# A change to a kernel

A Trainium2 kernel in Tile. Each change is traced through the code before it is run; then its result is given, and at the end why.

## The inputs

From the reference program:

~~~python
D_MODEL = 1024
BATCH = 1
SEQ = 512
DEPTH = 2
HEAD_DIM = 64
FOX_HEADS = 6
DIFF_HEADS = 4
DIFF_QK_DIM = 32
DIFF_V_DIM = 64
DSA_HEADS = 6
DSA_KV_DIM = 64
IDX_HEADS = 4
IDX_DIM = 64
DSA_TOPK = 256
ROPE_THETA = 500000.0
ROPE_FRACTION = 4
Q_BLOCK = 128
NORM_EPS = 1e-6
FFN_HIDDEN = -(-8 * D_MODEL // (3 * 256)) * 256
MIX_WIDTH = FOX_HEADS * HEAD_DIM + DIFF_HEADS * DIFF_V_DIM + DSA_HEADS * HEAD_DIM
SPLIT_SIZES = (
    FOX_HEADS * HEAD_DIM,
    FOX_HEADS * HEAD_DIM,
    FOX_HEADS * HEAD_DIM,
    FOX_HEADS,
    DIFF_HEADS * 2 * DIFF_QK_DIM,
    DIFF_HEADS * 2 * DIFF_QK_DIM,
    DIFF_HEADS * DIFF_V_DIM,
    DSA_HEADS * HEAD_DIM,
    DSA_KV_DIM,
    DSA_KV_DIM,
    IDX_HEADS * IDX_DIM,
    IDX_DIM,
    IDX_HEADS,
)
IN_WIDTH = sum(SPLIT_SIZES)
DEPTH_2 = 1
CHUNK = 64
LEFT_CHUNKS = 8
BAND = LEFT_CHUNKS + 1
ATTN_HEADS = 8
D_ATTN = ATTN_HEADS * HEAD_DIM
MAX_REL = 256
REL_FUTURE = CHUNK - 1
N_REL = REL_FUTURE + MAX_REL + 1
N_BRANCH = 2
def setup_inputs(seed=0):
    out = dict(first_inputs(seed))
    for name, value in second_inputs(seed + 1).items():
        if name != "x":
            out[name + "_2"] = value
    return out
def setup_inputs(seed=0):
    import zlib
    import numpy as np
    out = dict(_drawn_inputs(seed))
    spreads = {}
    factors = {'fox_qn': 5.565,
     'fox_kn': 5.888,
     'diff_qn': 3.655,
     'diff_kn': 3.068,
     'diff_subln': 3.412,
     'dsa_qn': 8.0,
     'dsa_kn': 5.714,
     'mix_norm_gain_2': 3.372,
     'b_gate_2': 5.967,
     'q_gain_2': 8.0,
     'k_gain_2': 8.0,
     'rel_bias_2': 3.531,
     'ssm_lambda_re_2': 64.0,
     'ssm_lambda_im_2': 3.157,
     'ssm_b_re_2': 3.153,
     'ssm_b_im_2': 3.804,
     'ssm_c_re_2': 3.437,
     'ssm_c_im_2': 3.564,
     'b_glu_2': 26.963,
     'group_bias_2': 35.522,
     'expert_bias_2': 36.451,
     'ffn_norm_gain_2': 5.537}
    for name, (base, spread) in spreads.items():
        noise = np.random.default_rng([zlib.crc32(name.encode()), seed]).standard_normal(out[name].shape)
        drawn = base * np.exp(spread * noise) if base else spread * noise
        out[name] = __import__('jax').numpy.asarray(drawn.astype(out[name].dtype))
    for name, factor in factors.items():
        out[name] = (out[name] * factor).astype(out[name].dtype)
    return out
~~~

## The kernel

This version passes the check below. Parts that the changes do not touch are left out, as marked.

~~~python
import math
from contextlib import ExitStack
from itertools import cycle
import numpy as np
import concourse.bass as bass
import concourse.tile as tile
from concourse import mybir
from concourse._compat import with_exitstack
from concourse.masks import make_identity
F32 = mybir.dt.float32
F32R = mybir.dt.float32r
BF16 = mybir.dt.bfloat16
F16 = mybir.dt.float16
I32 = mybir.dt.int32
AF = mybir.ActivationFunctionType
ALU = mybir.AluOpType
AX = mybir.AxisListType
PSUM = bass.MemoryType.PSUM
DRAM = bass.MemoryType.DRAM
P = 128
S = 512
D = 1024
NT = S // P
KD = D // P
EPS = 1e-6
NEG = -1e30
PSCALE = 2.0 ** 15
FFN = 2816
DEPTH = 2
MASKED = -1e38
TAKEN = -3e38
ATT_BUFS = 3
PRE = 16
MORE = 3
FQ, FK, FV, FF = 0, 384, 768, 1152
DQ, DK, DV = 1158, 1414, 1670
SQ, SK, SV = 1926, 2310, 2374
IQ, IK, IW = 2438, 2694, 2758
class Net:
    def __init__(self, ctx, tc, a):
        self.ctx, self.tc, self.nc, self.a = ctx, tc, tc.nc, a
        pool = lambda name, **k: ctx.enter_context(tc.tile_pool(name=name, **k))
        self.const = pool("const", bufs=1)
        self.ring = pool("ring", bufs=3)
        self.hp = pool("hp", bufs=2)
        self.psa = pool("psa", bufs=4, space=PSUM)
        self.psb = pool("psb", bufs=4, space=PSUM)
        self.dram = pool("dram", bufs=1, space=DRAM)
        self.tiny = pool("tiny", bufs=4)
        self.low = self.nc.vector
        self.raws = self.lows = self.rings = None
        self.turn = 0
        self.constants()
    def acc(self):
        return self.psa.tile([P, 512], F32, tag="acc", name="acc")
    def sm(self):
        return self.psb.tile([P, 512], F32, tag="sm", name="sm")
    def constants(self):
        nc, c = self.nc, self.const
        self.ident = c.tile([P, P], F32, name="ident")
        make_identity(nc, self.ident)
        self.identb = c.tile([P, P], BF16, name="identb")
        nc.vector.tensor_copy(self.identb, self.ident)
        tri = c.tile([P, P], F32, name="tri")
        nc.gpsimd.memset(tri, 0.0)
        nc.gpsimd.affine_select(out=tri, in_=tri, compare_op=ALU.is_ge, fill=-NEG, base=0, pattern=[[-1, P]], channel_multiplier=1)
        self.trib = c.tile([P, P], BF16, name="trib")
        nc.vector.tensor_copy(self.trib, tri)
        self.upto = c.tile([P, S], F32, name="upto")
        nc.gpsimd.memset(self.upto, 1.0)
        nc.gpsimd.affine_select(out=self.upto, in_=self.upto, compare_op=ALU.is_ge, fill=0.0, base=0, pattern=[[1, S]], channel_multiplier=-1)
        self.nhalf = c.tile([P, 64], F32, name="nhalf")
        nc.vector.memset(self.nhalf, -0.5)
        self.rope = c.tile([P, NT, 24], F32, name="rope")
        nc.sync.dma_start(out=self.rope, in_=self.a["rope"].rearrange("(t p) c -> p t c", p=P))
    def rsqrt(self, out, in_, scale):
        n = in_.free_size()
        t = self.tiny.tile([P, n], F32, tag="rs", name="rs")
        self.nc.vector.tensor_scalar(t, in_, scale, EPS, op0=ALU.mult, op1=ALU.add)
        self.nc.gpsimd.tensor_tensor(out=out, in0=t, in1=self.nhalf[:, :n], op=ALU.pow)
    def bcast_row(self, pool, src, n, name, tag=None):
        t = pool.tile([P, n], F32, name=name, tag=tag or name)
        self.nc.sync.dma_start(out=t, in_=src.partition_broadcast(P))
        return t
    def unit(self, parts, a, b):
        nc, n = self.nc, a * b
        raw = (self.raws or self.ring).tile([P, n], F32, tag="raw", name="raw")
        rv = raw.rearrange("p (a b) -> p a b", a=a)
        for dst, src in parts:
            nc.sync.dma_start(out=dst(rv), in_=src)
        ring = next(self.rings) if self.rings else self.ring
        hi = ring.tile([P, n], F32R, tag="hi", name="hi")
        lo = ring.tile([P, n], F32R, tag="lo", name="lo")
        nc.scalar.copy(hi, raw)
        low = next(self.lows) if self.lows else self.low
        low.tensor_tensor(out=lo, in0=raw, in1=hi.bitcast(F32), op=ALU.subtract)
        return hi.rearrange("p (a b) -> p a b", a=a), lo.rearrange("p (a b) -> p a b", a=a)
    def rows(self, w, r0, nr, c0, nc_):
        a = nr // P
        src = w[r0:r0 + nr, c0:c0 + nc_].rearrange("(k p) n -> p k n", p=P)
        return self.unit([(lambda v: v, src)], a, nc_)
    def mm3(self, out, l, r, start, stop):
        nc = self.nc
        nc.tensor.matmul(out, l[0], r[0], start=start, stop=False)
        nc.tensor.matmul(out, l[0], r[1], start=False, stop=False)
        nc.tensor.matmul(out, l[1], r[0], start=False, stop=stop)
    def big(self):
        return self.hp.tile([P, NT, D], F32, tag="big", name="big", bufs=1)
    def new_T(self):
        hi = [self.hp.tile([P, 4, S], F32R, tag="Th", name="Th") for _ in range(2)]
        lo = [self.hp.tile([P, 4, S], F32R, tag="Tl", name="Tl") for _ in range(2)]
        return hi, lo
    @staticmethod
    def Tk(T, k, sl=slice(None)):
        return T[0][k // 4][:, k % 4, sl], T[1][k // 4][:, k % 4, sl]
    def put_T(self, T, src, tb, g):
        nc = self.nc
        ps = self.sm()
        for c in range(4):
            nc.tensor.transpose(ps[:, c * P:(c + 1) * P], src[:, (4 * g + c) * P:(4 * g + c + 1) * P], self.ident)
        pv = ps.rearrange("p (c t) -> p c t", c=4)
        t = slice(tb * P, (tb + 1) * P)
        nc.scalar.copy(T[0][g][:, :, t], pv)
        nc.vector.tensor_sub(T[1][g][:, :, t], pv, T[0][g][:, :, t].bitcast(F32))
    def norm_T(self, x, gain, keep=None):
# ... lines 126 to 129 left out
        T = self.new_T()
        for tb in range(NT):
            h = h2 = big[:, 1 + tb % 3, :]
            ss = self.tiny.tile([P, 1], F32, tag="ss", name="ss")
            nc.scalar.activation(h, x[tb], AF.Square, accum_out=ss)
            r = self.tiny.tile([P, 1], F32, tag="r", name="r")
# ... lines 136 to 142 left out
    def project(self, T, w, c0, n):
        acc = [self.acc() for _ in range(NT)]
        for k2 in range(KD // 2):
            hi, lo = self.rows(w, k2 * 256, 256, c0, n)
            for kk in range(2):
                k = 2 * k2 + kk
                for tb in range(NT):
                    self.mm3(acc[tb][:, :n], self.Tk(T, k, slice(tb * P, (tb + 1) * P)), (hi[:, kk, :], lo[:, kk, :]), k == 0, k == KD - 1)
        return acc
    def qk_norm(self, acc, c0, H, d, gB, dst, name):
        nc, n = self.nc, H * d
        ss = self.tiny.tile([P, NT * H], F32, tag=f"ss{H}", name="ssq", bufs=2)
        for tb in range(NT):
            src = acc[tb][:, c0:c0 + n].rearrange("p (h d) -> p h d", h=H)
            sq = self.tmp.tile([P, n], F32, tag="sq", name="sq")
            nc.scalar.activation(sq, acc[tb][:, c0:c0 + n], AF.Square)
            nc.vector.tensor_mul(dst[:, tb, :].rearrange("p (h d) -> p h d", h=H), src, gB[:, None, :].to_broadcast([P, H, d]))
            nc.vector.tensor_reduce(ss[:, tb * H:(tb + 1) * H], sq.rearrange("p (h d) -> p h d", h=H), axis=AX.X, op=ALU.add)
        r = self.vp.tile([P, NT, H], F32, name="r" + name)
        self.rsqrt(r.rearrange("p t h -> p (t h)"), ss, 1.0 / d)
        return r
    def rotate(self, v, H, half, c0):
# ... lines 165 to 169 left out
        t = [self.tmp.tile([P, NT * H * half], F32, tag=f"rt{i}", name=f"rt{i}", bufs=1).rearrange("p (t h d) -> p t h d", t=NT, h=H) for i in range(4)]
# ... lines 171 to 176 left out
    def stack_pair(self, src):
        nc = self.nc
        ps = self.sm()
# ... lines 180 to 182 left out
        for i in range(2):
            T = self.stk.tile([P, S], F32R, tag="q", name="q", bufs=4)
# ... lines 185 to 189 left out
    def stack_dup(self, v, r, dup, d, tag, lows=None):
        nc, n = self.nc, dup * d
        t = self.stk.tile([P, NT, n], F32, tag="dup", name="dup")
# ... lines 193 to 198 left out
        ps = self.sm()
        for tb in range(NT):
            nc.tensor.transpose(ps[:n, tb * P:(tb + 1) * P], t[:, tb, :], self.ident)
        T = self.stk.tile([P, S], F32R, tag=tag, name=tag)
        nc.scalar.copy(T[:n], ps[:n])
        if lows is None:
            T2 = self.stk.tile([P, S], F32R, tag=tag + "l", name=tag + "l")
# ... lines 206 to 210 left out
    def v_parts(self, acc, c0, H, name):
        nc = self.nc
        v1 = self.vp.tile([P, NT, H, 66], BF16, name=name + "1", tag=name + "1", bufs=1)
        v2 = self.vp.tile([P, NT, H, 64], BF16, name=name + "2", tag=name + "2", bufs=1)
        v3 = self.vp.tile([P, NT, H, 64], BF16, name=name + "3", tag=name + "3", bufs=1)
        nc.gpsimd.memset(v1[:, :, :, 64:66], 1.0)
        for tb in range(NT):
            src = acc[tb][:, c0:c0 + H * 64].rearrange("p (h d) -> p h d", h=H)
            nc.scalar.copy(v1[:, tb, :, 0:64], src)
            t = self.tmp.tile([P, H * 64], F32, tag="vt", name="vt").rearrange("p (h d) -> p h d", h=H)
# ... lines 221 to 224 left out
    def attend(self, O, passes, n_k, vs, vh, S_, mask=None, add=None):
        nc = self.nc
        for blocks in ((1, 0), (2,), (3,)):
# ... lines 228 to 230 left out
            for qb in blocks:
# ... lines 232 to 234 left out
                L = (qb + 1) * P
# ... lines 236 to 241 left out
            for qb in blocks:
                L = (qb + 1) * P
                src = sp[:, at[qb]:at[qb] + L]
                m = self.tiny.tile([P, 1], F32, tag="m", name="m", bufs=8)
# ... lines 246 to 248 left out
                else:
                    sa = self.att.tile([P, S], F32, tag="sa", name="sa")[:, :L]
                    nc.vector.tensor_tensor_reduce(out=sa, in0=src, in1=w, scale=1.0, scalar=3e38, op0=ALU.add, op1=ALU.min, accum_out=m)
                    src = sa
                p = ps[qb] = self.att.tile([P, S], F32, tag="p", name="p")[:, :L]
# ... lines 254 to 258 left out
            ph = self.att.tile([P, S], F16, tag="ph", name="ph")
            pl = self.att.tile([P, S], F16, tag="pl", name="pl")
# ... lines 261 to 274 left out
    def staged(n, prepare, body, finish):
        ready = prepare(0)
        for h in range(n):
            ahead = prepare(h + 1) if h + 1 < n else None
            body(h, ready)
            ready = ahead
            if h:
                finish(h - 1)
        finish(n - 1)
    def S_all(self):
        self.turn += 1
        return self.sm() if self.turn % 5 == 0 else self.acc()
    def new_O(self):
        return self.sm()[:, :NT * 66].rearrange("p (t d) -> p t d", t=NT)
    def put_o(self, O, dst, f=None):
        nc = self.nc
        r = self.tiny.tile([P, NT, 1], F32, tag="ri", name="ri")
        nc.vector.reciprocal(r, O[:, :, 64:65])
        if f is not None:
            nc.vector.tensor_scalar(r, r, f, None, op0=ALU.mult)
        nc.vector.tensor_mul(dst, O[:, :, 0:64], r.to_broadcast([P, NT, 64]))
    def log_sigmoid(self, z, n):
        nc = self.nc
        t = lambda i: self.tmp.tile([P, n], F32, tag=f"ls{i}", name=f"ls{i}", bufs=1)
# ... lines 299 to 313 left out
    def mixer(self, x, l):
        nc, a, tc = self.nc, self.a, self.tc
        with ExitStack() as st:
            pool = lambda n, b, **k: st.enter_context(tc.tile_pool(name=f"{n}{l}", bufs=b, **k))
            self.tmp, self.stk, self.vp = pool("tmp", 2), pool("stk", 2), pool("vp", 1)
            xd = a["x"][0] if l == 0 else self.spill_x(x, f"xd{l}")
            T = self.norm_T(x, a["attn_norm"][l])
            self.xs.close()
            self.low = nc.gpsimd
            with tc.tile_pool(name=f"att{l}", bufs=ATT_BUFS, side="right") as self.att:
                OT = self._mixer(T, l, a["w_in"][l])
# ... lines 325 to 327 left out
    def _mixer(self, T, l, w):
# ... lines 329 to 331 left out
        def gain(name, d, f=1.0):
            t = self.bcast_row(one, a[name][l], d, name)
            if f != 1.0:
                nc.vector.tensor_scalar(t, t, f, None, op0=ALU.mult)
            return t
# ... lines 337 to 341 left out
        lam = one.tile([P, 4], F32, name="lam")
        for i in range(2):
            u = self.bcast_row(one, a[f"diff_lq{i + 1}"][l], 32, f"lq{i}")
            v = self.bcast_row(one, a[f"diff_lk{i + 1}"][l], 32, f"lk{i}")
            t = one.tile([P, 32], F32, name=f"lqk{i}")
# ... lines 347 to 353 left out
        sqk = one.tile([P, NT, 7 * 64], F32, name="sqk")
        r_sk = self.qk_norm(acc, 0, 1, 64, g_sk, sqk[:, :, 384:448], "sk")
        sv = self.v_parts(acc, SV - SK, 1, "sv")
        ix = one.tile([P, NT, 5 * 64], F32, name="ix")
        iw = one.tile([P, NT, 4], F32, name="iw")
# ... lines 359 to 365 left out
        for qb in range(1, NT):
            work[qb] = one.tile([P, (qb + 1) * P], F32, name=f"work{qb}")
        for h in range(4):
# ... lines 369 to 371 left out
            for qb in range(1, NT):
                L = (qb + 1) * P
# ... lines 374 to 376 left out
                rl = self.att.tile([P, S], F32, tag="p", name="rl")[:, :L]
# ... lines 378 to 382 left out
        for qb in range(1, NT):
            L = (qb + 1) * P
            nc.gpsimd.affine_select(out=work[qb][:, L - P:L], in_=work[qb][:, L - P:L], compare_op=ALU.is_ge, fill=MASKED, base=0, pattern=[[-1, P]], channel_multiplier=1)
        def topk_rounds(n):
            for _ in range(n):
                for qb in range(1, NT):
                    m8 = self.tiny.tile([P, 8], F32, tag=f"m8{qb}", name="m8", bufs=2)
                    nc.vector.max(m8, work[qb])
                    nc.vector.match_replace(out=work[qb], in_to_replace=m8, in_values=work[qb], imm_value=TAKEN)
        acc = self.project(T, w, DQ, 512)
        dqk = one.tile([P, NT, 512], F32, name="dqk")
# ... lines 394 to 399 left out
        fqk = one.tile([P, NT, 768], F32, name="fqk")
        box = {}
        def scaled(dst, r):
            for tb in range(NT):
                v = dst[:, tb, :].rearrange("p (h d) -> p h d", d=64)
                nc.gpsimd.tensor_tensor(out=v, in0=v, in1=r[:, tb, :, None].to_broadcast([P, 6, 64]), op=ALU.mult)
        def fill_fq():
            acc = self.project(T, w, FQ, 384)
            r = self.qk_norm(acc, 0, 6, 64, g_fq, fqk[:, :, 0:384], "fq")
            scaled(fqk[:, :, 0:384], r)
        def fill_fk():
            acc = self.project(T, w, FK, 384)
            box["rk"] = self.qk_norm(acc, 0, 6, 64, g_fk, fqk[:, :, 384:768], "fk")
        def fill_fv():
            acc = self.project(T, w, FV, 390)
            box["v"] = self.v_parts(acc, 0, 6, "fv")
            z = one.tile([P, NT, 6], F32, name="z")
# ... lines 417 to 422 left out
            crow = one.tile([6, S], F32, name="crow")
            nc.scalar.copy(crow, cp[0:6, :])
            box["c"] = self.dram.tile([6, S], F32, name=f"cd{l}")
            nc.sync.dma_start(out=box["c"], in_=crow)
        def fill_sq():
            acc = self.project(T, w, SQ, 384)
            r = self.qk_norm(acc, 0, 6, 64, g_sq, sqk[:, :, 0:384], "sq")
            self.rotate(sqk.rearrange("p t (h d) -> p t h d", h=7), 7, 8, 0)
            scaled(sqk[:, :, 0:384], r)
        fill = [fill_fq, None, fill_fk, None, fill_fv, None, fill_sq, None]
        o = self.big()
        def out_T(c):
            ps = self.sm()
            for tb in range(NT):
                nc.tensor.transpose(ps[:, tb * P:(tb + 1) * P], o[:, tb, c * P:(c + 1) * P], self.ident)
            hi, lo = self.Tk(box["OT"], c)
            nc.scalar.copy(hi, ps)
            nc.vector.tensor_sub(lo, ps, hi.bitcast(F32))
        od = o[:, :, 384:640].rearrange("p t (h d) -> p t h d", h=4)
        def diff_prep(j):
            q = self.stack_dup(dqv[:, :, j, :], r_dq[:, :, j], 3, 32, "k", (64, 96))
            k = self.stack_dup(dqv[:, :, 8 + j, :], r_dk[:, :, j], 3, 32, "kl", (32, 64))
            return q, k
        def diff_body(j, qk):
            h = j // 2
            O = self.new_O()
# ... lines 449 to 451 left out
            else:
                t = self.tmp.tile([P, NT, 64], F32, tag="dt", name="dt")
# ... lines 454 to 459 left out
        ss = self.tiny.tile([P, NT * 4], F32, tag="ssd", name="ssd", bufs=1)
        for tb in range(NT):
            sq = self.tmp.tile([P, 256], F32, tag="dsq", name="dsq")
            nc.scalar.activation(sq, o[:, tb, 384:640], AF.Square)
            nc.vector.tensor_reduce(ss[:, tb * 4:(tb + 1) * 4], sq.rearrange("p (h d) -> p h d", h=4), axis=AX.X, op=ALU.add)
        r = self.tiny.tile([P, NT * 4], F32, tag="rd", name="rd", bufs=1)
# ... lines 466 to 472 left out
        for qb in range(1, NT):
            sel[qb] = one.tile([P, (qb + 1) * P], BF16, name=f"sel{qb}")
# ... lines 475 to 477 left out
        def prep(h):
# ... lines 479 to 488 left out
            cB = one.tile([P, S], F32, name="cB", tag="cB", bufs=2)
            nc.sync.dma_start(out=cB, in_=box["c"][h].partition_broadcast(P))
            return q, k, cB
        def body(h, ready):
            q, k, cB = ready
            O = self.new_O()
            passes = [(q, k[0]), (q, k[1])]
            if h < 6:
                self.attend(O, passes, P, box["v"], h, self.S_all, mask=self.trib, add=lambda qb: cB[:, 0:(qb + 1) * P])
                self.put_o(O, o[:, :, h * 64:(h + 1) * 64])
            else:
                self.attend(O, passes, P, sv, 0, self.S_all, add=lambda qb: sel[qb])
                self.put_o(O, o[:, :, 256 + h * 64:256 + (h + 1) * 64])
        def finish(h):
            if h == 0:
                out_T(3)
                out_T(4)
            if h % 2:
                out_T(h // 2 if h < 6 else 2 + h // 2)
        self.staged(12, prep, body, finish)
        return box["OT"]
    def out_add(self, x, T, w, order):
        nc = self.nc
        for half in range(2):
            acc = [self.acc() for _ in range(NT)]
            for i, k in enumerate(order):
                hi, lo = self.rows(w, k * P, P, half * 512, 512)
                for tb in range(NT):
                    self.mm3(acc[tb], self.Tk(T, k, slice(tb * P, (tb + 1) * P)), (hi[:, 0, :], lo[:, 0, :]), i == 0, i == len(order) - 1)
            for tb in range(NT):
                xs = x[tb][:, half * 512:(half + 1) * 512]
                nc.vector.tensor_add(xs, xs, acc[tb])
    def ffn(self, x, l, side=iter(())):
        nc, a = self.nc, self.a
        wg, wd = a["w_gate_up"][l], a["w_down"][l]
        T = self.norm_T(x, a["ffn_norm"][l])
        self.low = nc.vector
        with ExitStack() as st:
            hid = st.enter_context(self.tc.tile_pool(name=f"hid{l}", bufs=12))
            tmp = st.enter_context(self.tc.tile_pool(name=f"ft{l}", bufs=2))
            for c0, cn in ((0, 12), (12, 10)):
                hs = []
                for c in range(c0, c0 + cn):
                    pg = []
                    for off in (0, FFN):
                        hi, lo = self.rows(wg, 0, D, off + c * P, P)
                        ps = self.sm()
                        for k in range(KD):
                            xh, xl = self.Tk(T, k)
                            nc.tensor.matmul(ps, hi[:, k, :], xh, start=k == 0, stop=False)
                            nc.tensor.matmul(ps, hi[:, k, :], xl, start=False, stop=False)
                            nc.tensor.matmul(ps, lo[:, k, :], xh, start=False, stop=k == KD - 1)
                        pg.append(ps)
                    g = tmp.tile([P, S], F32, tag="g", name="g")
                    nc.scalar.activation(g, pg[0], AF.Silu)
                    nc.vector.tensor_mul(g, g, pg[1])
                    hh = hid.tile([P, S], F32R, tag="hh", name="hh")
                    hl = hid.tile([P, S], F32R, tag="hl", name="hl")
                    nc.scalar.copy(hh, g)
                    nc.vector.tensor_sub(hl, g, hh.bitcast(F32))
                    hs.append((hh, hl))
                    next(side, None)
                for half in range(2):
                    acc = [self.acc() for _ in range(NT)]
                    for j in range(0, cn, 2):
                        next(side, None)
                        hi, lo = self.rows(wd, (c0 + j) * P, 2 * P, half * 512, 512)
                        for jj in range(2):
                            hh, hl = hs[j + jj]
                            for tb in range(NT):
                                t = slice(tb * P, (tb + 1) * P)
                                self.mm3(acc[tb], (hh[:, t], hl[:, t]), (hi[:, jj, :], lo[:, jj, :]), j + jj == 0, j + jj == cn - 1)
                    for tb in range(NT):
                        xs = x[tb][:, half * 512:(half + 1) * 512]
                        nc.vector.tensor_add(xs, xs, acc[tb])
            for _ in side:
                pass
    def open_x(self, src):
        self.xs = ExitStack()
        xp = self.xs.enter_context(self.tc.tile_pool(name="xp", bufs=1, side="right"))
        x = [xp.tile([P, D], F32, name=f"x{tb}") for tb in range(NT)]
        for tb in range(NT):
            self.nc.sync.dma_start(out=x[tb], in_=src[tb * P:(tb + 1) * P, :])
        return x
    def store_x(self, x, dst):
        for tb in range(NT):
            self.nc.sync.dma_start(out=dst[tb * P:(tb + 1) * P, :], in_=x[tb])
    def spill_x(self, x, name):
        xd = self.dram.tile([S, D], F32, name=name)
        self.store_x(x, xd)
        return xd
def rope_constants():
    def tables(d):
        rot = d // 4
        inv = (np.float32(1.0) / (np.float32(500000.0) ** (np.arange(0, rot, 2, dtype=np.float32) / np.float32(rot)))).astype(np.float32)
        ang = np.arange(S, dtype=np.float32)[:, None] * inv[None, :]
        return np.cos(ang).astype(np.float32), np.sin(ang).astype(np.float32)
    c64, s64 = tables(64)
    c32, s32 = tables(32)
    return np.ascontiguousarray(np.concatenate([c64, s64, c32, s32], axis=1))
NS = 8
NG, GC, NP = 32, 16, 64
Q = 8
NJ = S // Q
REL = 639
def second(self, x):
    nc, a, tc = self.nc, self.a, self.tc
    w = a["w_in_2"][0]
    with ExitStack() as st:
        def pool(stack, name, bufs=1, side="left"):
            return stack.enter_context(tc.tile_pool(name=name, bufs=bufs, side=side))
        xd = self.spill_x(x, "xd2")
        T = self.norm_T(x, a["mix_norm_gain_2"][0])
        self.low = nc.gpsimd
        self.xs.close()
        right = st.enter_context(ExitStack())
        self.vp = qkv = pool(right, "qkv2", side="right")
        with ExitStack() as st2:
# ... lines 607 to 619 left out
            qt = qkv.tile([P, NT, 512], F32, name="qt2")
            kt = qkv.tile([P, NT, 512], F32, name="kt2")
# ... lines 622 to 630 left out
            rr = qkv.tile([8, REL], F32, name="rr", tag="bias", bufs=2)
# ... lines 632 to 635 left out
            rel = self.dram.tile([8, REL], F32, name="rel")
# ... lines 637 to 639 left out
        yS = [(ys.tile([P, S], F32R, name=f"ysh{i}"), ys.tile([P, S], F32R, name=f"ysl{i}")) for i in range(4)]
        bg = ys.tile([P, 16], F32, name="bg")
        with ExitStack() as st2:
            self.sp = pool(st2, "glu", side="right")
            bgt = self.sp.tile([16, P], F32, name="bgt")
# ... lines 645 to 650 left out
        yA = [(ya.tile([P, S], F32R, name=f"yah{i}"), ya.tile([P, S], F32R, name=f"yal{i}")) for i in range(4)]
        big = self.big()
        o = big[:, :, 0:512]
        part = [big[:, n, 512:1024] if n < 4 else ya.tile([P, S], F32, name=f"part{n}") for n in range(KD)]
        gp = pool(mid, "gate", 2)
        wb = a["w_branch_2"][0]
        def branch(br, n, Y, dst):
            hi, lo = self.rows(w, 0, D, 2048 + br * D + n * P, P)
            ps = self.acc()
            for k in range(KD):
                self.mm3w(ps, (hi[:, k, :], lo[:, k, :]), self.Tk(T, k), k == 0, k == KD - 1)
            g = gp.tile([P, S], F32, tag="g", name="g")
            nc.scalar.activation(g, ps, AF.Sigmoid, bias=bg[:, br * KD + n:br * KD + n + 1])
            hi, lo = self.rows(wb, br * 512, 512, n * P, P)
            ps = self.acc()
            for k in range(4):
                self.mm3w(ps, (hi[:, k, :], lo[:, k, :]), Y[k], k == 0, k == 3)
            nc.vector.tensor_mul(dst if dst is not None else g, g, ps)
            return g
        with ExitStack() as st2:
            self.stk = pool(st2, "stk2", 2, side="right")
            self.att = pool(st2, "att2", ATT_BUFS, side="right")
            pair = {}
            def prep(h):
                bias = qkv.tile([P, S], F32, name="bias", tag="bias", bufs=2)
                nc.sync.dma_start(out=bias, in_=bass.AP(tensor=rel.tensor, offset=rel.offset + h * REL, ap=[[1, P], [1, S]]))
                nc.gpsimd.memset(bias[0:64, 0:64], -NEG)
                if h % 2 == 0:
                    pair["q"] = self.stack_pair(lambda tb: qt[:, tb, h * 64:(h + 2) * 64])
                k = self.stack_dup(kt[:, :, h * 64:(h + 1) * 64], r_k[:, :, h], 2, 64, "k")
                return pair["q"][h % 2], k, bias
            def body(h, ready):
                q, k, bias = ready
                O = self.new_O()
                self.attend(O, [(q, k[0]), (q, k[1])], P, vs, h, self.sm if h < 3 else self.S_all, add=lambda qb: bias[:, 0:(qb + 1) * P][:, ::-1])
                self.put_o(O, o[:, :, h * 64:(h + 1) * 64])
                branch(1, h, yS, part[h])
            def finish(h):
                if h % 2:
                    c = h // 2
                    ps = self.sm()
                    for tb in range(NT):
                        nc.tensor.transpose(ps[:, tb * P:(tb + 1) * P], o[:, tb, c * P:(c + 1) * P], self.ident)
                    nc.scalar.copy(yA[c][0], ps)
                    nc.vector.tensor_sub(yA[c][1], ps, yA[c][0].bitcast(F32))
            self.staged(8, prep, body, finish)
        right.close()
        self.low = nc.vector
        x = self.open_x(xd)
        with ExitStack() as st2:
            mg = st2.enter_context(tc.tile_pool(name="merge", bufs=1, side="right"))
            M = [(mg.tile([P, S], F32R, name=f"mh{i}"), mg.tile([P, S], F32R, name=f"ml{i}")) for i in range(KD)]
            for n in range(KD):
                g = branch(0, n, yA, None)
                nc.vector.tensor_add(g, g, part[n])
                nc.scalar.copy(M[n][0], g)
                nc.vector.tensor_sub(M[n][1], g, M[n][0].bitcast(F32))
            mid.close()
            self.pre = self.ctx.enter_context(tc.tile_pool(name="pre", bufs=PRE))
            wo = a["w_out_2"][0]
            for half in range(2):
                acc = [self.acc() for _ in range(NT)]
                for k in range(0, KD, 2):
                    hi, lo = self.rows(wo, k * P, 2 * P, half * 512, 512)
                    for kk in range(2):
                        for tb in range(NT):
                            t = slice(tb * P, (tb + 1) * P)
                            mh, ml = M[k + kk]
                            self.mm3(acc[tb], (mh[:, t], ml[:, t]), (hi[:, kk, :], lo[:, kk, :]), k + kk == 0, k + kk == KD - 1)
                for tb in range(NT):
                    xs = x[tb][:, half * 512:(half + 1) * 512]
                    nc.vector.tensor_add(xs, xs, acc[tb])
    return x
def mm3w(self, out, w, r, start, stop):
    nc = self.nc
    nc.tensor.matmul(out, w[0], r[0], start=start, stop=False)
    nc.tensor.matmul(out, w[0], r[1], start=False, stop=False)
    nc.tensor.matmul(out, w[1], r[0], start=False, stop=stop)
Net.mm3w = mm3w
Net.second = second
WID = NS * (3 * P + 3 * NJ)
def ssm_prepare(self, sp):
    nc, a = self.nc, self.a
    E = nc.vector
    t = lambda sh, name, dt=F32, **k: sp.tile(sh, dt, name=name, **k)
    self.ssm_par = [self.dram.tile([P, WID], F32, name=f"par{i}") for i in range(NG // NS)]
    lamT = t([P, 2, NG], "lamT")
    for i, nm in enumerate(("ssm_lambda_re_2", "ssm_lambda_im_2")):
        ld = t([NG, NP], f"ld{i}")
        nc.sync.dma_start(out=ld, in_=a[nm][0])
        ps = self.sm()
        nc.tensor.transpose(ps[0:NP, 0:NG], ld, self.ident[0:NG, 0:NG])
        for h in range(2):
            nc.scalar.copy(lamT[64 * h:64 * h + 64, i, :], ps[0:NP, 0:NG])
    lre, lim = lamT[:, 0, :], lamT[:, 1, :]
    step = self.bcast_row(sp, a["ssm_log_step_2"][0], NG, "step")
    nc.scalar.activation(step, step, AF.Exp)
    tn = {}
    def T(name, n=NG):
        if name not in tn:
            tn[name] = t([P, n], "c_" + name)
        return tn[name]
# ... lines 753 to 757 left out
    ki, kf, h = sp.tile([P, NG], I32, name="c_ki"), T("kf"), T("h")
# ... lines 759 to 768 left out
    E.tensor_scalar(h, h, 0.5, None, op0=ALU.mult)
    h2, sn, cs = T("h2"), T("sn"), T("cs")
    E.tensor_mul(h2, h, h)
    def series(out, first, last):
        E.tensor_scalar(out, h2, (-1.0) ** (last // 2) / math.factorial(last), (-1.0) ** (last // 2 - 1) / math.factorial(last - 2), op0=ALU.mult, op1=ALU.add)
        for k in range(last - 4, first - 1, -2):
            E.tensor_mul(out, out, h2)
            E.tensor_scalar(out, out, (-1.0) ** (k // 2) / math.factorial(k), None, op0=ALU.add)
# ... lines 777 to 783 left out
    E.tensor_scalar(ui, ui, 2.0, None, op0=ALU.mult)
# ... lines 785 to 793 left out
    def cmul(outr, outi, ar, ai, br, bi, shape):
        v = [z[:, :int(np.prod(shape[1:]))] for z in (t1, t2)]
        if len(shape) == 3:
            v = [z.rearrange("p (a b) -> p a b", a=shape[1]) for z in v]
        E.tensor_mul(v[0], ar, br)
        E.tensor_mul(v[1], ai, bi)
        E.tensor_sub(outr, v[0], v[1])
        E.tensor_mul(v[0], ar, bi)
        E.tensor_mul(v[1], ai, br)
        E.tensor_add(outi, v[0], v[1])
# ... lines 804 to 810 left out
    A, B = t([P, NG, Q + 1], "A"), t([P, NG, Q + 1], "B")
# ... lines 812 to 832 left out
    R = T("R")
# ... lines 834 to 848 left out
    for hf in range(NG // NS):
# ... lines 850 to 855 left out
        for dst, nm in ((bre, "ssm_b_re_2"), (bim, "ssm_b_im_2")):
# ... lines 857 to 867 left out
        BK = t([P, NS, GC], "BK", tag="BK")
        E.tensor_copy(BK[0:64], B1[0:64])
        E.tensor_copy(BK[64:128], B2[64:128])
        E.tensor_scalar(B2, B2, nsgn, None, op0=ALU.mult)
        yield
        C1, C2 = t([P, NS, GC], "C1", tag="C1"), t([P, NS, GC], "C2", tag="C2")
        for nm, dst, sc in (("ssm_c_re_2", C1, sgn), ("ssm_c_im_2", C2, None)):
# ... lines 875 to 891 left out
        W = t(sh, "W", tag="wt2")
# ... lines 893 to 909 left out
        K = t([P, NS, P], "K", tag="K")
        nc.gpsimd.memset(K, 0.0)
        kb = t([GC, NS, P], "kb", tag="wt2")
# ... lines 913 to 942 left out
        E.tensor_scalar(ei, ei, sgn, None, op0=ALU.mult)
# ... lines 944 to 948 left out
def ssm(self, acc):
    nc, sp = self.nc, self.sp
    E = nc.vector
    um = sp.tile([P, NG, 4, GC], F32, name="um")
    for r in range(4):
        nc.scalar.copy(um[:, :, r, :], acc[r].rearrange("p (g c) -> p g c", g=NG))
    perm = sp.tile([P, P], F32, name="perm")
# ... lines 956 to 958 left out
    t = lambda sh, name, dt=F32, **k: sp.tile(sh, dt, name=name, bufs=2, **k)
    for hf in range(NG // NS):
# ... lines 961 to 965 left out
        U = t([P, NS, NJ], "U", tag="U")
# ... lines 967 to 973 left out
        X = t([P, NS, NJ], "X", tag="X")
        z = t([P, NS, NJ], "z", tag="z")
        for q in range(NS // 8):
            ps = self.sm()
            for i in range(8):
                g = 8 * q + i
                nc.tensor.matmul(ps[:, i * NJ:(i + 1) * NJ], W1[:, g, :], U[:, g, :], start=True, stop=True)
            nc.scalar.copy(X[:, 8 * q:8 * q + 8, :].rearrange("p g j -> p (g j)"), ps)
        for q in range(NS // 8):
            qs = slice(8 * q, 8 * q + 8)
            f = lambda v: v[:, qs, :].rearrange("p g j -> p (g j)")
            ps = self.sm()
            nc.tensor.matmul(ps, perm, f(X), start=True, stop=True)
            E.tensor_mul(f(z), ps, f(ei))
            E.tensor_mul(f(X), f(X), f(er))
            E.tensor_add(f(X), f(X), f(z))
        fl = lambda v: v.rearrange("p g j -> p (g j)")
        E.tensor_tensor_scan(fl(z), fl(Rt), fl(X), 0.0, op0=ALU.mult, op1=ALU.add)
        St = t([P, NS, NJ + 1], "St", tag="St")
        E.memset(St[:, :, 0:1], 0.0)
        for q in range(NS // 8):
            qs = slice(8 * q, 8 * q + 8)
            f = lambda v: v[:, qs, :].rearrange("p g j -> p (g j)")
            ps = self.sm()
            nc.tensor.matmul(ps, perm, f(z), start=True, stop=True)
# ... lines 999 to 1009 left out
def glu(self, zj, yS):
    nc, a, sp = self.nc, self.a, self.sp
    E = nc.vector
    t = lambda sh, name, dt=F32, **k: sp.tile(sh, dt, name=name, **k)
    Z = []
    for c in range(4):
        ps = self.sm()
        for q in range(Q):
            nc.tensor.transpose(ps[:, q * NJ:(q + 1) * NJ], zj[:, q, 8 * c:8 * c + 8, :].rearrange("p g c -> p (g c)"), self.ident[0:64, 0:64])
        zf = t([P, S], f"zf{c}")
        nc.scalar.copy(zf.rearrange("p (j q) -> p q j", q=Q), ps.rearrange("p (q j) -> p q j", q=Q))
        zh, zl = t([P, S], f"zh{c}", F32R), t([P, S], f"zl{c}", F32R)
        nc.scalar.copy(zh, zf)
        E.tensor_sub(zl, zf, zh.bitcast(F32))
        Z.append((zf, zh, zl))
    bgl = t([P, 4], "bgl")
    bgt = t([4, P], "bglt")
    nc.sync.dma_start(out=bgt, in_=a["b_glu_2"].rearrange("o (n p) -> (o n) p", p=P))
    ps = self.sm()
    nc.tensor.transpose(ps[:, 0:4], bgt, self.ident[0:4, 0:4])
    E.tensor_copy(bgl, ps[:, 0:4])
    acc = [self.acc() for _ in range(4)]
    for k in range(0, 4, 2):
        hi, lo = self.rows(a["w_glu_2"][0], k * P, 2 * P, 0, 512)
        for kk in range(2):
            for c in range(4):
                cs_ = slice(c * P, (c + 1) * P)
                self.mm3w(acc[c], (hi[:, kk, cs_], lo[:, kk, cs_]), Z[k + kk][1:], k + kk == 0, k + kk == 3)
    for c in range(4):
        g = t([P, S], "glu", tag="glu")
        nc.scalar.activation(g, acc[c], AF.Sigmoid, bias=bgl[:, c:c + 1])
        E.tensor_mul(g, g, Z[c][0])
        nc.scalar.copy(yS[c][0], g)
        E.tensor_sub(yS[c][1], g, yS[c][0].bitcast(F32))
NE, EG, DE = 16, 4, 256
OUT_OF_RANGE = 4096.0
def route(self, T, sp, wp):
    nc, a = self.nc, self.a
    E = nc.vector
    t = lambda sh, name, dt=F32, **k: sp.tile(sh, dt, name=name, **k)
    rw = wp.tile([P, KD, P], F32, name="rw")
    nc.gpsimd.memset(rw, 0.0)
    nc.sync.dma_start(out=rw[:, :, 0:4], in_=a["w_group_router_2"][0].rearrange("(k p) n -> p k n", p=P))
    nc.sync.dma_start(out=rw[:, :, 4:20], in_=a["w_expert_router_2"][0].rearrange("(k p) n -> p k n", p=P))
    rh, rl = wp.tile([P, KD, P], F32R, name="rh"), wp.tile([P, KD, P], F32R, name="rl")
    nc.scalar.copy(rh, rw)
    E.tensor_sub(rl, rw, rh.bitcast(F32))
    b0 = t([1, 20], "b0")
    nc.sync.dma_start(out=b0[:, 0:4], in_=a["group_bias_2"])
    nc.sync.dma_start(out=b0[:, 4:20], in_=a["expert_bias_2"])
    ps = self.sm()
    nc.tensor.transpose(ps[0:20, 0:1], b0, self.ident[0:1, 0:1])
    bias = t([20, 1], "rb")
    E.tensor_copy(bias, ps[0:20, 0:1])
    ps = self.acc()
    for k in range(KD):
        self.mm3w(ps, (rh[:, k, :], rl[:, k, :]), self.Tk(T, k), k == 0, k == KD - 1)
    lt = t([20, S], "lt")
    nc.scalar.activation(lt, ps[0:20], AF.Identity, bias=bias)
    ps = self.sm()
    for tb in range(NT):
        nc.tensor.transpose(ps[:, tb * 20:(tb + 1) * 20], lt[:, tb * P:(tb + 1) * P], self.ident[0:20, 0:20])
    lg = t([P, NT, 20], "lg")
# ... lines 1073 to 1079 left out
    def softmax(out, x):
        E.tensor_reduce(m, x, axis=AX.X, op=ALU.max)
        E.tensor_sub(out, x, m[:, :, None].to_broadcast(sh))
        nc.scalar.activation(out, out, AF.Exp)
        E.tensor_reduce(m, out, axis=AX.X, op=ALU.add)
        E.reciprocal(m, m)
        E.tensor_mul(out, out, m[:, :, None].to_broadcast(sh))
    def first_max(val, hot, x):
        E.tensor_reduce(val, x, axis=AX.X, op=ALU.max)
        E.tensor_tensor(out=d, in0=x, in1=val[:, :, None].to_broadcast(sh), op=ALU.is_equal)
        E.tensor_mul(d, d, order)
        E.tensor_reduce(m, d, axis=AX.X, op=ALU.max)
        E.tensor_tensor(out=hot, in0=d, in1=m[:, :, None].to_broadcast(sh), op=ALU.is_equal)
# ... lines 1093 to 1116 left out
    sh4 = [P, NT, 4, 4]
    gates, member = t([P, NT, NE], "gates"), t([P, NT, NE], "member")
    v4 = lambda x: x.rearrange("p t (g e) -> p t g e", g=4)
    E.tensor_mul(v4(gates), ge[:, :, None, :].to_broadcast(sh4), gh[:, :, :, None].to_broadcast(sh4))
    E.tensor_mul(v4(member), h1[:, :, None, :].to_broadcast(sh4), gh[:, :, :, None].to_broadcast(sh4))
    return gates, member
def moe(self, x, out):
    nc, a, tc = self.nc, self.a, self.tc
    E = nc.vector
    hd = self.dram.tile([S, D], F32, name="hd")
    T = self.norm_T(x, a["ffn_norm_gain_2"][0], keep=hd)
    self.store_x(x, out)
    with ExitStack() as st:
        pool = lambda n, b, **k: st.enter_context(tc.tile_pool(name=n, bufs=b, **k))
        sp, self.ep = pool("route", 1), pool("experts", 2)
        with tc.tile_pool(name="router", bufs=1, side="right") as wp:
            gates, member = route(self, T, sp, wp)
        self.xs.close()
        more = pool("more", MORE, side="right")
        self.rings = cycle((self.ring, more))
        T = self.new_T()
        big = self.big()
        self.raws, self.lows = self.pre, cycle((E, nc.gpsimd, E))
        self.xparts = cycle([[v[g][:, 2 * i:2 * i + 2].rearrange("p a (k t) -> p (a k) t", t=P) for v in T] for g in range(2) for i in range(2)])
        self.xes, self.ys = cycle([big[:, 0], big[:, 1]]), cycle([big[:, 2], big[:, 3]])
        t = lambda sh, name, dt=F32, **k: sp.tile(sh, dt, name=name, **k)
        mb = t([P, NT, NE], "mb", BF16)
        E.tensor_copy(mb, member)
        before = t([P, P], "before", BF16)
        ones = t([P, P], "ones", BF16)
# ... lines 1147 to 1149 left out
        ps = self.sm()
# ... lines 1151 to 1156 left out
        place = t([P, NT, NE], "place")
        E.tensor_scalar(place, member, OUT_OF_RANGE, -OUT_OF_RANGE, op0=ALU.mult, op1=ALU.add)
        E.tensor_add(place.rearrange("p t e -> p (t e)"), place.rearrange("p t e -> p (t e)"), ps[:, 0:NT * NE])
        most = t([P, 1], "most")
# ... lines 1161 to 1164 left out
        pi = t([P, 1], "pidx", I32)
        nc.gpsimd.iota(pi, pattern=[[0, 1]], base=0, channel_multiplier=1)
        E.tensor_copy(vals[:, :, :, 0], pi[:, 0:1, None].to_broadcast([P, NT, NE]))
        for b in range(NT):
            E.memset(vals[:, b, :, 1:2], float(b))
        E.memset(vals[:, :, :, 2:3], 1.0)
        rest = t([P, NT, NE], "rest")
        E.tensor_copy(vals[:, :, :, 3], gates)
        E.tensor_sub(rest, gates, vals[:, :, :, 3])
        E.tensor_copy(vals[:, :, :, 4], rest)
        E.tensor_sub(rest, rest, vals[:, :, :, 4])
        E.tensor_copy(vals[:, :, :, 5], rest)
        ii = t([P, P], "ii", I32)
        self.slot = t([P, P], "slot")
        nc.gpsimd.iota(ii, pattern=[[1, P]], base=0, channel_multiplier=0)
        E.tensor_copy(self.slot, ii)
        self.place, self.vals, self.hd = place, vals, hd
        lists = []
        for es in ((0, 1), (2, 3), (4, 5, 6, 7), (8, 9, 10, 11), (12, 13, 14, 15)):
            sl = slots(self, es, 0, sp, f"a{es[0]}")
            lists += [(sl, i) for i in range(len(es))]
        self.staged(NE, lambda e: expert_in(self, e, *lists[e]), lambda e, hid: expert_out(self, e, *lists[e], hid, out), lambda e: None)
        n = nc.values_load(mosti[0:1, 0:1], min_val=0, max_val=S)
        with tc.If(n > P):
            for e in range(NE):
                for k in range(1, NT):
                    sl = slots(self, [e], k, sp, "b")
                    expert_out(self, e, sl, 0, expert_in(self, e, sl, 0), out)
def slots(self, es, k, sp, tag):
    nc = self.nc
    E = nc.vector
    n = len(es)
    ps = self.sm()
    for i, e in enumerate(es):
        hot = self.ep.tile([P, NT, P], BF16, tag="hot", name="hot")
        pl = self.place
        if k:
            pl = self.ep.tile([P, NT, NE], F32, tag="pl", name="pl")
            E.tensor_scalar(pl, self.place, -float(k * P), None, op0=ALU.add)
        E.tensor_tensor(out=hot, in0=self.slot[:, None, :].to_broadcast([P, NT, P]), in1=pl[:, :, e, None].to_broadcast([P, NT, P]), op=ALU.is_equal)
        for b in range(NT):
            nc.tensor.matmul(ps[:, i * 6:(i + 1) * 6], hot[:, b, :], self.vals[:, b, e, :], start=b == 0, stop=b == NT - 1)
    v = sp.tile([P, n, 6], F32, name="sv" + tag, tag="sv" + tag)
    E.tensor_copy(v.rearrange("p n c -> p (n c)"), ps[:, 0:6 * n])
    tok = sp.tile([P, 2, n], F32, name="st" + tag, tag="st" + tag)
# ... lines 1210 to 1212 left out
    ti = sp.tile([P, 2, n], I32, name="si" + tag, tag="si" + tag)
    E.tensor_copy(ti, tok)
    g = sp.tile([P, n], F32, name="sg" + tag, tag="sg" + tag)
# ... lines 1216 to 1218 left out
def expert_in(self, e, sl, i):
    nc, a, ep = self.nc, self.a, self.ep
    E = nc.vector
    ti, g = sl
    xe = next(self.xes)
    nc.gpsimd.indirect_dma_start(out=xe, out_offset=None, in_=self.hd, in_offset=bass.IndirectOffsetOnAxis(ap=ti[:, 0, i:i + 1], axis=0))
    xh, xl = next(self.xparts)
    fl = lambda v: v.rearrange("p k t -> p (k t)")
    for q in range(2):
        ps = self.sm()
        for c in range(4):
            nc.tensor.transpose(ps[:, c * P:(c + 1) * P], xe[:, (4 * q + c) * P:(4 * q + c + 1) * P], self.ident)
        h, l = fl(xh[:, 4 * q:4 * q + 4]), fl(xl[:, 4 * q:4 * q + 4])
        nc.scalar.copy(h, ps)
        E.tensor_sub(l, ps, h.bitcast(F32))
    ps = self.acc()
    wg, wu = a["w_e_gate_2"][0, e], a["w_e_up_2"][0, e]
    for k2 in range(KD // 2):
        rows = slice(k2 * 256, k2 * 256 + 256)
        hi, lo = self.unit([(lambda v, j=j: v[:, :, j * DE:(j + 1) * DE], w[rows].rearrange("(k p) n -> p k n", p=P)) for j, w in enumerate((wg, wu))], 2, 2 * DE)
        for kk in range(2):
            k = 2 * k2 + kk
            self.mm3(ps, (xh[:, k], xl[:, k]), (hi[:, kk, :], lo[:, kk, :]), k == 0, k == KD - 1)
    s = ep.tile([P, DE], F32, tag="s", name="s")
    nc.scalar.activation(s, ps[:, 0:DE], AF.Silu)
    E.scalar_tensor_tensor(s, ps[:, DE:2 * DE], g[:, i:i + 1], s, op0=ALU.mult, op1=ALU.mult)
    ps = self.sm()
    for c in range(2):
        nc.tensor.transpose(ps[:, c * P:(c + 1) * P], s[:, c * P:(c + 1) * P], self.ident)
    hh, hl = ep.tile([P, 2, P], F32R, tag="hh", name="hh"), ep.tile([P, 2, P], F32R, tag="hl", name="hl")
    nc.scalar.copy(fl(hh), ps[:, 0:2 * P])
    E.tensor_sub(fl(hl), ps[:, 0:2 * P], fl(hh).bitcast(F32))
    return hh, hl
def expert_out(self, e, sl, i, hid, out):
    nc, a = self.nc, self.a
    E = nc.vector
# ... lines 1255 to 1259 left out
    for c in range(2):
        hi, lo = self.rows(wd, c * P, P, 0, D)
        for half in range(2):
            hs = slice(half * 512, half * 512 + 512)
            self.mm3(acc[half], (hh[:, c], hl[:, c]), (hi[:, 0, hs], lo[:, 0, hs]), c == 0, c == 1)
    nc.scalar.copy(y[:, 0:512], acc[0])
    E.tensor_copy(y[:, 512:1024], acc[1])
    nc.gpsimd.indirect_dma_start(out=out, out_offset=bass.IndirectOffsetOnAxis(ap=ti[:, 1, i:i + 1], axis=0), in_=y, in_offset=None, bounds_check=S - 1, oob_is_err=False, compute_op=ALU.add)
Net.moe = moe
_INS = ["x", "attn_norm", "w_in", "fox_fb", "fox_qn", "fox_kn", "diff_qn", "diff_kn", "diff_lq1", "diff_lk1", "diff_lq2", "diff_lk2",
        "diff_subln", "dsa_qn", "dsa_kn", "w_out", "ffn_norm", "w_gate_up", "w_down", "mix_norm_gain_2", "w_in_2", "b_gate_2", "q_gain_2",
        "k_gain_2", "rel_bias_2", "ssm_lambda_re_2", "ssm_lambda_im_2", "ssm_log_step_2", "ssm_b_re_2", "ssm_b_im_2", "ssm_c_re_2",
        "ssm_c_im_2", "ssm_d_2", "w_glu_2", "b_glu_2", "w_branch_2", "w_out_2", "ffn_norm_gain_2", "w_group_router_2", "group_bias_2",
        "w_expert_router_2", "expert_bias_2", "w_e_gate_2", "w_e_up_2", "w_e_down_2"]
@with_exitstack
def net_kernel(ctx, tc, a, out):
    n = Net(ctx, tc, a)
    x = n.open_x(a["x"][0])
    for l in range(DEPTH):
        x = n.mixer(x, l)
        if l < DEPTH - 1:
            n.ffn(x, l)
        else:
            with tc.tile_pool(name="prep", bufs=1) as sp:
                n.ffn(x, l, ssm_prepare(n, sp))
    x = n.second(x)
    n.moe(x, out)
def kernel(**inputs):
    import concourse.bacc as bacc
    from concourse.bass_utils import run_bass_kernel_spmd
    nc = bacc.Bacc("TRN2", target_bir_lowering=False, num_devices=1)
    given = {n: np.ascontiguousarray(inputs[n]) for n in _INS}
    given["rope"] = rope_constants()
    arrays, a = {}, {}
    for n, v in given.items():
        arrays[f"in_{n}_dram"] = v
        a[n] = nc.dram_tensor(f"in_{n}_dram", v.shape, mybir.dt.from_np(v.dtype), kind="ExternalInput").ap()
    out = nc.dram_tensor("out_0_dram", (1, S, D), F32, kind="ExternalOutput").ap()
    with tile.TileContext(nc, schedule_with_timeline_sim=True) as tc:
        net_kernel(tc, a, out[0])
    r = run_bass_kernel_spmd(nc, [arrays], core_ids=[0])
    return r.results[0]["out_0_dram"]
~~~

## The check

Each version is built for the chip and then run in the instruction-level simulator with its race detector on. The run must end, and the outputs must be finite and agree with the reference within bounds. A version can fail by a data race, a semaphore race, a deadlock, NaN or inf, wrong values, a read of memory that it has not written, or a refusal by the build. The simulator fills memory that was never written with NaN and refuses most reads of bytes that still belong to an earlier tile. Tile gives a tile its slot at its first write; tiles of one tag take their slots in the order in which the code first writes them, while other ready work may be reordered; a deadlock over slots is found when the kernel is built.

## Change 1, to the kernel above

~~~diff
--- before.py
+++ after.py
@@ -30,7 +30,7 @@
 MASKED = -1e38
 TAKEN = -3e38
 ATT_BUFS = 3
-PRE = 16
+PRE = 15
 MORE = 3
 FQ, FK, FV, FF = 0, 384, 768, 1152
 DQ, DK, DV = 1158, 1414, 1670
@@ -720,6 +720,8 @@
                 for tb in range(NT):
                     xs = x[tb][:, half * 512:(half + 1) * 512]
                     nc.vector.tensor_add(xs, xs, acc[tb])
+    self.more_ = ExitStack()
+    self.more = self.more_.enter_context(tc.tile_pool(name="more", bufs=MORE, side="right"))
     return x
 def mm3w(self, out, w, r, start, stop):
     nc = self.nc
@@ -1043,17 +1045,12 @@
         E.tensor_sub(yS[c][1], g, yS[c][0].bitcast(F32))
 NE, EG, DE = 16, 4, 256
 OUT_OF_RANGE = 4096.0
-def route(self, T, sp, wp):
+def route(self, T, sp):
     nc, a = self.nc, self.a
     E = nc.vector
     t = lambda sh, name, dt=F32, **k: sp.tile(sh, dt, name=name, **k)
-    rw = wp.tile([P, KD, P], F32, name="rw")
-    nc.gpsimd.memset(rw, 0.0)
-    nc.sync.dma_start(out=rw[:, :, 0:4], in_=a["w_group_router_2"][0].rearrange("(k p) n -> p k n", p=P))
-    nc.sync.dma_start(out=rw[:, :, 4:20], in_=a["w_expert_router_2"][0].rearrange("(k p) n -> p k n", p=P))
-    rh, rl = wp.tile([P, KD, P], F32R, name="rh"), wp.tile([P, KD, P], F32R, name="rl")
-    nc.scalar.copy(rh, rw)
-    E.tensor_sub(rl, rw, rh.bitcast(F32))
+    part = lambda i, n, nm: (lambda v: v[:, :, i:i + n], a[nm][0].rearrange("(k p) n -> p k n", p=P))
+    rh, rl = self.unit([part(0, 4, "w_group_router_2"), part(4, 16, "w_expert_router_2")], KD, 20)
     b0 = t([1, 20], "b0")
     nc.sync.dma_start(out=b0[:, 0:4], in_=a["group_bias_2"])
     nc.sync.dma_start(out=b0[:, 4:20], in_=a["expert_bias_2"])
@@ -1063,7 +1060,7 @@
     E.tensor_copy(bias, ps[0:20, 0:1])
     ps = self.acc()
     for k in range(KD):
-        self.mm3w(ps, (rh[:, k, :], rl[:, k, :]), self.Tk(T, k), k == 0, k == KD - 1)
+        self.mm3w(ps[0:20], (rh[:, k, :], rl[:, k, :]), self.Tk(T, k), k == 0, k == KD - 1)
     lt = t([20, S], "lt")
     nc.scalar.activation(lt, ps[0:20], AF.Identity, bias=bias)
     ps = self.sm()
@@ -1129,11 +1126,8 @@
     with ExitStack() as st:
         pool = lambda n, b, **k: st.enter_context(tc.tile_pool(name=n, bufs=b, **k))
         sp, self.ep = pool("route", 1), pool("experts", 2)
-        with tc.tile_pool(name="router", bufs=1, side="right") as wp:
-            gates, member = route(self, T, sp, wp)
-        self.xs.close()
-        more = pool("more", MORE, side="right")
-        self.rings = cycle((self.ring, more))
+        gates, member = route(self, T, sp)
+        self.rings = cycle((self.ring, self.more))
         T = self.new_T()
         big = self.big()
         self.raws, self.lows = self.pre, cycle((E, nc.gpsimd, E))
@@ -1284,6 +1278,8 @@
                 n.ffn(x, l, ssm_prepare(n, sp))
     x = n.second(x)
     n.moe(x, out)
+    n.more_.close()
+    n.xs.close()
 def kernel(**inputs):
     import concourse.bacc as bacc
     from concourse.bass_utils import run_bass_kernel_spmd
~~~

### Trace

1. The hunks, in order.
- `PRE = 15`: pool `pre` (left side, tag `raw`) goes from 16 slots to 15.
- End of `second`: a pool `more` (right side, 3 bufs) is opened on a stack of its own, `self.more_`, after the `with ExitStack() as st` block.
- `route`: argument `wp` and tiles `rw`, `rh`, `rl` of [P, 8, 128] go, with one memset, one copy and one subtract. `self.unit` with two parts, a = 8, b = 20, replaces them.
- The router matmul writes `ps[0:20]`, no longer all 128 partitions.
- `moe`: pool `router`, `self.xs.close()` and the local `more` go. `self.rings` cycles over `self.ring` and `self.more`.
- `net_kernel`: `n.more_.close()`, then `n.xs.close()`, after `moe`.

2. Do the right-side pools close in stack order? In `second`, `right.close()` comes first, then `open_x(xd)` puts `xp` on the right, then `merge` opens and closes with `st2`, and then `more` opens. The right side therefore holds xp, more. `moe` opens only `route` and `experts` in the printed lines, both on the left and closed by its `st`. At the end `more_` closes, then `xs`, which is last in, first out. `self.more_` is set before `moe` reads `self.more`. `pre` stays on `ctx` as before.

3. Does `more` reuse the bytes of `merge` too early? `merge` holds 8 pairs of [P, 512], and their last readers are the `mm3` calls of the out projection. The first write of a `more` tile comes in the second `unit` call of `expert_in`, long afterwards, and Tile places the wait between the old tile's release and the new one's first write. The question closes on Tile's release tracking.

4. The unit call. `part(0, 4, "w_group_router_2")` parses as a tuple: the inner lambda's body ends at the comma, so dst is `lambda v: v[:, :, i:i + n]` and src is the rearranged AP. i and n are per-call arguments, so there is no late binding. `unit` makes raw [P, 160] and views it as [P, 8, 20].
Part 0 writes columns 0:4 and part 1 writes 4:20 of every k. 4 + 16 = 20, so all 160 elements are written before `nc.scalar.copy(hi, raw)`. The old memset covered columns 20 to 127, which no longer exist. No NaN can enter from there.

5. Which pools and engine does that call use? `self.raws`, `self.lows` and `self.rings` are None from `__init__` and are set in `moe` only after `route`. So raw, hi and lo all come from `self.ring`, whose slots are sized for 1024 elements by other users of those tags. `self.low` is `nc.vector`, set in `second` after `right.close()`. hi is F32R and is bitcast to F32 for the subtract, as in every other call. All three are in SBUF. The three tiles need one slot each of three, so no cycle of waits arises.

6. Operands of the new matmul. Stationary `rh[:, k, :]` is [128, 20] F32R, contiguous, starting at k * 80 bytes: 0 for k = 0, 320 for k = 4, 560 for k = 7, all multiples of 4. Moving is `Tk(T, k)`, [128, 512]. Output `ps[0:20]` is [20, 512], exactly one bank, starting at partition 0.
Is a stationary width that is no multiple of 32 a hazard? The Trainium skill's PSUM page says a first matmul of a group clears the written bits over the bank and the quadrants it writes, rounded up to 32 partitions, and describes float32r matmuls under that rule. Here that is quadrant 0. Start is set only at k == 0 on the first of the three products, so the other 23 accumulate. Only one group is open in that tile.
The activation reads `ps[0:20]`, precisely what was written; partitions 20 to 127 have no reader. Each output row depends only on its own stationary column, so dropping 108 zero columns leaves the 20 values the same.

7. Removal of `self.xs.close()`. The readers of x in `moe` are `norm_T` and `self.store_x(x, out)`. Keeping xp only lengthens x's life. The scatter-adds into `out` follow the stores through the dependency on the DRAM tensor, not through the close. Nothing loses a wait.

8. PRE = 15. Each raw tile is written by its DMAs, read by the scalar copy and the subtract, then released. The ring may be any depth from 1 up, and no code indexes it by 16. `self.rings` still alternates as before, so hi and lo of one call come from one pool. There are 3 + 3 slots as before. No deadlock follows from the count.

9. Space, which is where the change costs something. xp (4 * 4096 = 16384) now stands beside `more` (3 * 2 * 4096 = 24576). Bytes per partition inside `moe`:
- const: 512 + 256 + 512 + 256 + 2048 + 256 + 384 = 4224.
- ring: 3 * 3 * 4096 = 36864.
- hp: Th 16384, Tl 16384, big 16384, giving 49152.
- tiny: rs about 512, the other printed tags about 1472, giving about 1984.
- pre: 15 * 4096 = 61440.
- experts: hot 2048, pl 512, s 2048, hh 2048, hl 2048, giving 8704.
- more 24576 and xp 16384.
Sum without `route`: 203328. The usable size is about 208 KiB, or about 212,800, which leaves about 9,500 for `route`.

10. `route`, printed tiles rounded to 32 bytes: b0 96, rb 32, lt 2048, lg 320, gates 256, member 256, mb 128, before 256, ones 256, place 256, most 32, vals 768 (taking bf16, since three parts of the gate are split off), pidx 32, rest 256, ii 512, slot 512, giving 6016. The printed tiles of `slots`: two pairs at 160, three fours at 192, tag b at 128, giving 1024. That is 7040.
The left-out lines of `route` and `moe` hold further small tiles ([P, 4, 4] is 64 bytes, [P, 4, 4, 4] is 256). About 2,460 bytes remain for them, so the printed lines fit but the total cannot be closed. With PRE at 16 the sum would be 4096 higher and would not fit, so 15 is the depth that this layout needs.

11. The other peak: the end of `second` holds const, ring, hp, tiny, pre, xp and merge: 92224 + 61440 + 16384 + 32768 = 202816. The old version had 206912 there and built, so this point is easier now. After `merge` closes, `more` is smaller than it was.

12. Weighing. Values, ordering, initialisation and pool order all close. The riskiest new access is the 20-column stationary read with output `ps[0:20]`, closed by the two parts that fill 4 + 16 columns and by the read of exactly those 20 partitions. The remaining doubt is a build refusal for space in `moe`, where the margin is some hundreds of bytes after unseen small tiles. The printed lines show no overflow, so the forecast is a pass.

Verdict before the run: it passes the check (chance of passing: 71 in 100).

### Result

The version passed the check.

## Why change 1 passed

A near version was refused by the build:

~~~text
ValueError: Not enough space for pool "experts" with 8.5 kb per partition, max_allocated=0 in MemoryType.SB. There was 5.90625 kb per partition left
  Pool allocated at kernel.py:1127
  line 1295, in kernel: net_kernel(tc, a, out[0])
~~~

From that version to this one:

~~~diff
--- before.py
+++ after.py
@@ -31,5 +31,5 @@
 TAKEN = -3e38
 ATT_BUFS = 3
-PRE = 16
+PRE = 15
 MORE = 3
 FQ, FK, FV, FF = 0, 384, 768, 1152
~~~

Space in SBUF is the tight place. Opening `more` at the end of `second` and moving `n.xs.close()` behind `n.moe(x, out)` keeps `xp` (4 x 4096 = 16384 bytes) beside `more` (24576 bytes) while `route` and `experts` are placed. `PRE = 15` gives back one `raw` slot of 4096 bytes, so the expert part of `moe` carries 12288 bytes more than before; against the old peak of `moe`, `xp` beside the 12288-byte `router` pool, it is 8192 bytes more.

The near version has `PRE = 16`, its only difference. The message says that `experts` needs 8.5 KiB and 5.90625 KiB was left. One slot fewer makes that 9.90625 KiB, so `experts` fits with 1.40625 KiB (1440 bytes) over. The rule, from the message, is that the pools open together must fit in a partition.

The new router load also holds: `part(0, 4, ...)` and `part(4, 16, ...)` fill all 20 columns of each of the 8 blocks before `nc.scalar.copy(hi, raw)`, and the activation reads exactly the `ps[0:20]` that the matmuls write. `xp` opens before `more` and closes after it, so the right-side pools close in stack order.

On a chip. No chip run of this version is shown, and a pass in the simulator leaves that open.

The trace in hindsight. The forecast was right. Steps 9 and 10 decided it: the recount gives 203328 bytes without `route`, 8704 for `experts`, as the message's 8.5 KiB, and 7040 for the printed small tiles. The claim that `PRE` at 16 "would not fit" is what the near version's run shows.

Step 12 is false in "the margin is some hundreds of bytes": it is 5.90625 + 4 - 8.5 = 1.40625 KiB, 1440 bytes.

Steps 9 and 10 rested on an estimate for `tiny` ("about 1984") and on left-out lines of `route` and `moe`. The result settles that open space doubt, and in the simulator the `[128, 20]` stationary operand of step 6.

To carry over. When a change makes a pool outlive the point where it used to close, add up in bytes every pool open at the opening of each pool that opens while it stays open, and check that any buffer count lowered in the same change covers the shortfall there.
